# A change to a kernel

A Trainium2 kernel in Tile for eight cores. Each change is traced through the code before it is run; then its result is given, and at the end why.

## The inputs

From the reference program:

~~~python
D_MODEL = 1024
BATCH = 1
SEQ = 512
DEPTH = 1
ATTN_HEADS = 8
ATTN_KV_HEADS = 2
ATTN_GROUP = ATTN_HEADS // ATTN_KV_HEADS
HEAD_DIM = 64
WINDOW = 128
BLOCK = 128
NUM_BUCKETS = 32
MAX_DISTANCE = 128
GLA_HEADS = 4
GLA_KEY_DIM = D_MODEL // 2
GLA_VAL_DIM = D_MODEL
GLA_HEAD_K = GLA_KEY_DIM // GLA_HEADS
GLA_HEAD_V = GLA_VAL_DIM // GLA_HEADS
GLA_GATE_RANK = 16
GLA_GATE_TAU = 16.0
GLA_CHUNK = 64
D_FF = -(-8 * D_MODEL // (3 * 256)) * 256
PLE_DIM = 256
EPS = 1e-6
SPLITS = (ATTN_HEADS * HEAD_DIM, ATTN_KV_HEADS * HEAD_DIM, ATTN_KV_HEADS * HEAD_DIM,
          GLA_KEY_DIM, GLA_KEY_DIM, GLA_VAL_DIM, GLA_GATE_RANK, GLA_VAL_DIM,
          D_MODEL, D_MODEL)
D_IN = (ATTN_HEADS * HEAD_DIM + 2 * ATTN_KV_HEADS * HEAD_DIM + 2 * GLA_KEY_DIM
        + 2 * GLA_VAL_DIM + GLA_GATE_RANK + 2 * D_MODEL)
kernel_name = "hybrid_swa_gla_gated_merge"
_first_inputs = setup_float32
_narrow_inputs = setup_float32
~~~

The reference program's inputs, by name, type and shape, before any split over the cores:

~~~text
x: bfloat16 [1, 512, 1024]
p: bfloat16 [1, 1, 512, 256]
w_in: bfloat16 [1, 1024, 5904]
w_gk2: bfloat16 [1, 16, 512]
b_gk: bfloat16 [1, 512]
sinks: bfloat16 [1, 8]
rel_table: bfloat16 [32, 8]
w_proj_attn: bfloat16 [1, 512, 1024]
w_proj_gla: bfloat16 [1, 1024, 1024]
gla_norm: bfloat16 [1, 256]
w_out: bfloat16 [1, 1024, 1024]
norm_mix: bfloat16 [1, 1024]
norm_ffn: bfloat16 [1, 1024]
w_ffn_in: bfloat16 [1, 1024, 5632]
w_ffn_out: bfloat16 [1, 2816, 1024]
norm_ple: bfloat16 [1, 1024]
w_ple_gate: bfloat16 [1, 1024, 1024]
w_ple: bfloat16 [1, 256, 1024]
norm_final: bfloat16 [1024]
~~~

## The kernel

This version passes the check below.

~~~python
import contextlib
import math
import numpy as np
import ml_dtypes
import concourse.bass as bass
from concourse import mybir
from concourse.libnrt import ArmIdentity, logical_to_physical_core_id
from concourse.kernels.custom_comms.operand import get_peer_info
BF = mybir.dt.bfloat16
F32 = mybir.dt.float32
U16 = mybir.dt.uint16
ACT = mybir.ActivationFunctionType
ALU = mybir.AluOpType
POOL = mybir.EngineType.Pool
GROUPS = [list(range(8))]
ALL = ("core_a", "core_b", "hbm")
TG = ("core_a", "core_b")
LN_EXP = "natural_log_exp_and_others"
EXP_TANH = "exp_and_others"
RSQRT = "abs_reciprocal_sqrt_and_small"
SILU_TANH = "silu_and_others"
D = 1024
S = 512
EPS = 1e-6
ZMIN = -160.0
FF = 1408
EXT = 384
WINDOW = 4
def input_shard_spec():
    return {
        "p": (None, None, TG, None),
        "w_gk2": (None, None, TG),
        "b_gk": (None, TG),
        "sinks": (None, ALL),
        "rel_table": (None, ALL),
        "w_proj_attn": (None, None, "hbm"),
        "w_proj_gla": (None, None, "hbm"),
        "w_out": (None, "hbm", None),
        "w_ffn_out": (None, "hbm", None),
        "w_ple_gate": (None, None, "hbm"),
        "w_ple": (None, None, "hbm"),
        "norm_final": ("hbm",),
    }
def _bucket(dist):
    if dist < 16:
        return dist
    large = 16 + int(np.float32(np.log(np.float32(dist / 16.0))) / np.float32(math.log(8.0)) * np.float32(16))
    return min(large, 31)
def _onehot():
    t = np.zeros((33, EXT), dtype=np.float32)
    for m in range(EXT):
        dist = 255 - m
        if 0 <= dist < 128:
            t[_bucket(dist), m] = -1.0
        else:
            t[32, m] = 1e30
    return t.astype(ml_dtypes.bfloat16)
def kernel(tc, ins, outs):
    nc = tc.nc
    V, A, PE, G, SP = nc.vector, nc.scalar, nc.tensor, nc.gpsimd, nc.sync
    out = outs[0]
    c_onehot = nc.inline_tensor(_onehot(), name="c_onehot")
    with contextlib.ExitStack() as stk:
        sb = stk.enter_context(tc.sbuf_pool(name="sb", bufs=1))
        rot = stk.enter_context(tc.sbuf_pool(name="rot", bufs=2))
        dr = stk.enter_context(tc.tile_pool(name="dr", bufs=1, space=bass.MemoryType.DRAM))
        pp = stk.enter_context(tc.psum_pool(name="pp", bufs=1))
        stk.enter_context(tc.manual_schedule())
        def T(shape, dt, name):
            return sb.tile(shape, dt, name=name)
        BANKS = {"mm": 4, "acc": 2, "tr": 2}
        def bank(tag="mm", dt=F32, name=None):
            return pp.tile([128, 512 if dt == F32 else 1024], dt, tag=tag, bufs=BANKS[tag], name=name or tag)
        early_cm = tc.sbuf_pool(name="early", bufs=1)
        early = early_cm.__enter__()
        def E(shape, dt, name):
            return early.tile(shape, dt, name=name)
        loads = []
        def wload(dst, src, after=None):
            d = SP.dma_start(out=dst, in_=src)
            for dep in ([loads[-WINDOW]] if len(loads) >= WINDOW else []) + ([after] if after else []):
                tc.add_manual_dep(
                    d.ins, dep.ins.name,
                    mybir.DependencyInfo(mybir.DependencyClass.Sync, mybir.DependencyReason.DATA), reason="load window",
                )
            loads.append(d)
        def rsqrt(dst, src):
            A.activation(dst, src, ACT.Abs_reciprocal_sqrt, bias=epst[:])
        def pow_rsqrt(dst, src):
            G.tensor_tensor(dst, src, neghalf[:], ALU.pow)
        x_sb = E([128, 4, D], BF, "x_sb")
        xr = ins["x"][0].rearrange("(t p) d -> p t d", p=128)
        vecA = E([9, 128], BF, "vecA")
        tab = E([32, 1], BF, "tab")
        onehot = E([33, EXT], BF, "onehot")
        w_gk = E([128, 8, 16], BF, "w_gk")
        w_gk2 = E([16, 128], BF, "w_gk2")
        win = ins["w_in"][0].rearrange("(k p) n -> p k n", p=128)
        A.dma_start(out=vecA[0:8, :], in_=ins["norm_mix"][0].rearrange("(k p) -> k p", p=128))
        for t in range(4):
            SP.dma_start(out=x_sb[:, t, :], in_=xr[:, t, :])
        A.preload_act_table_set(LN_EXP)
        zero = T([128, 512], BF, "zero")
        V.memset(zero[:], 0.0)
        epst = T([128, 1], F32, "epst")
        V.memset(epst[:], EPS)
        neghalf = T([128, 1], F32, "neghalf")
        G.memset(neghalf[:], -0.5)
        ident = T([128, 128], BF, "ident")
        G.memset(ident[:], 0.0)
        G.affine_select(out=ident[:], in_=ident[:], compare_op=ALU.not_equal, fill=1.0, base=0, pattern=[[-1, 128]], channel_multiplier=1)
        tabx = E([33, 128], BF, "tabx")
        G.dma_start(out=tab[:], in_=ins["rel_table"][:, :])
        G.dma_start(out=onehot[:], in_=c_onehot[:])
        G.dma_start(out=w_gk2[:], in_=ins["w_gk2"][0])
        G.dma_start(out=vecA[8:9, :], in_=ins["b_gk"][:, :])
        sink_b = E([128, 1], BF, "sink_b")
        G.dma_start(out=sink_b[:], in_=ins["sinks"][0].partition_broadcast(128))
        G.memset(tabx[32:33, :], 1.0)
        mask = E([128, 256], BF, "mask")
        dT = E([128, 512], BF, "dT")
        G.memset(dT[:], 0.0)
        G.memset(mask[:], 1.0)
        G.affine_select(out=mask[:], in_=mask[:], compare_op=ALU.is_ge, fill=0.0, base=0, pattern=[[0, 2], [1, 128]], channel_multiplier=-1)
        G.tensor_copy(tabx[0:32, :], tab[:].to_broadcast([32, 128]))
        sink = E([128, 1], F32, "sink")
        nsink = E([128, 1], F32, "nsink")
        G.tensor_copy(sink[:], sink_b[:])
        G.tensor_scalar(nsink[:], sink[:], -1.0, None, ALU.mult)
        def warmup(n):
            ps = bank("mm", name="warm")
            for _ in range(n):
                PE.matmul(ps[:], lhsT=zero[:, 0:128], rhs=zero[:], start=True, stop=True)
        SP.dma_start(out=w_gk[:], in_=win[:, :, 2816:2832])
        pid = SP.partition_id()
        hh = SP.snap(pid // 2)
        par = SP.snap(pid % 2)
        kvh = SP.snap(pid // 4)
        def wcols(dst, start, n):
            wload(dst, win[:, :, bass.ds(start, n)])
        w_qk = E([128, 8, 128], BF, "w_qk")
        w_kg = E([128, 8, 128], BF, "w_kg")
        w_qg = E([128, 8, 128], BF, "w_qg")
        w_tm = E([128, 8, 320], BF, "w_tm")
        w_gt = E([128, 8, 2, 128], BF, "w_gt")
        wcols(w_kg[:], 1280 + hh * 128, 128)
        wcols(w_qg[:], 768 + hh * 128, 128)
        wcols(w_qk[:, :, 0:64], pid * 64, 64)
        wcols(w_qk[:, :, 64:128], 512 + kvh * 64, 64)
        wcols(w_tm[:, :, 0:128], 1792 + pid * 128, 128)
        wcols(w_tm[:, :, 128:192], 640 + kvh * 64, 64)
        wcols(w_tm[:, :, 192:320], 2832 + pid * 128, 128)
        vecB = E([18, 128], BF, "vecB")
        SP.dma_start(out=vecB[0:8, :], in_=ins["norm_ffn"][0].rearrange("(k p) -> k p", p=128))
        SP.dma_start(out=vecB[8:16, :], in_=ins["norm_ple"][0].rearrange("(k p) -> k p", p=128))
        SP.dma_start(out=vecB[16:18, :], in_=ins["gla_norm"][0].rearrange("(k p) -> k p", p=128))
        w_pa = T([128, 4, 512], BF, "w_pa")
        w_pg = T([128, 8, 512], BF, "w_pg")
        p_sb = T([128, 256], BF, "p_sb")
        w_pl = T([128, 2, 512], BF, "w_pl")
        w_o = T([128, 4, D], BF, "w_o")
        w1 = T([128, 8, 2 * FF], BF, "w1")
        nf = T([128, 512], BF, "nf")
        for g in range(2):
            for w in range(2):
                wcols(w_gt[:, :, g, w * 64 : w * 64 + 64], 3856 + 1024 * g + 512 * w + pid * 64, 64)
        wpa_r = ins["w_proj_attn"][0].rearrange("(r p) n -> p r n", p=128)
        for h in range(2):
            wload(w_pa[:, 2 * h : 2 * h + 2, :], wpa_r[:, 2 * h : 2 * h + 2, :])
        wload(p_sb[:], ins["p"][0, 0])
        wload(w_pl[:], ins["w_ple"][0].rearrange("(k p) n -> p k n", p=128))
        wpg_r = ins["w_proj_gla"][0].rearrange("(r p) n -> p r n", p=128)
        for h in range(4):
            wload(w_pg[:, 2 * h : 2 * h + 2, :], wpg_r[:, 2 * h : 2 * h + 2, :])
        wo_r = ins["w_out"][0].rearrange("(k p) n -> p k n", p=128)
        w1r = ins["w_ffn_in"][0].rearrange("(k p) n -> p k n", p=128)
        CH = [(0, 512), (512, 512), (1024, 384)]
        send_a = T([128, 8, 64], BF, "send_a")
        recv_a = T([128, 8, 64], BF, "recv_a")
        send_g = T([128, 8, 65], F32, "send_g")
        recv_g = T([128, 8, 65], F32, "recv_g")
        send_gate = [T([128, 8, 64], BF, f"send_gate{g}") for g in range(2)]
        recv_gate = [T([128, 8, 64], BF, f"recv_gate{g}") for g in range(2)]
        warmup(4)
        psx = [[bank("tr", BF), bank("tr", BF)], [bank("acc", BF), bank("acc", BF)]]
        def xT(t):
            for k in range(8):
                o = (k % 4) * 256 + (t % 2) * 128
                PE.transpose(psx[t // 2][k // 4][:, o : o + 128], x_sb[:, t, k * 128 : k * 128 + 128], ident[:])
        hT = E([128, 8, S], BF, "hT")
        vecTA = E([128, 8], F32, "vecTA")
        bgk = E([128, 1], F32, "bgk")
        def xev(tp, then=None):
            for k in range(4):
                if k == 1 and then:
                    then()
                for eng, kk in ((V, k), (A, k + 4)):
                    src = psx[tp][kk // 4][:, k * 256 : k * 256 + 256]
                    dst = hT[:, kk, tp * 256 : tp * 256 + 256]
                    if eng is V:
                        V.tensor_scalar(dst, src, vecTA[:, kk : kk + 1], None, ALU.mult)
                    else:
                        A.activation(dst, src, ACT.Copy, scale=vecTA[:, kk : kk + 1])
        ssq = E([128, 4], F32, "ssq")
        rsx = E([128, 4], F32, "rsx")
        rsh = E([128, 4], F32, "rsh")
        hilo = E([128, 4, 2], BF, "hilo")
        def ssq_act(t):
            junk = rot.tile([128, D], BF, tag="junk", bufs=1, name="junk")
            A.activation(junk[:], x_sb[:, t, :], ACT.Square, scale=1.0 / 32.0, accum_out=ssq[:, t : t + 1])
        def ssq_dve(t):
            junk = rot.tile([128, D], BF, tag="junkv", bufs=1, name="junkv")
            V.tensor_tensor_reduce(
                out=junk[:], in0=x_sb[:, t, :], in1=x_sb[:, t, :], scale=1.0 / D, scalar=0.0,
                op0=ALU.mult, op1=ALU.add, accum_out=ssq[:, t : t + 1],
            )
        psv = bank("mm", BF)
        PE.transpose(psv[:, 0:8], vecA[0:8, :], ident[0:8, 0:8])
        V.tensor_copy(vecTA[:], psv[:, 0:8])
        xT(0)
        ssq_act(0)
        xT(1)
        ssq_dve(1)
        ssq_act(2)
        xev(0)
        xT(2)
        xT(3)
        pse = bank("mm")
        PE.matmul(pse[:, 0:EXT], lhsT=tabx[:], rhs=onehot[:], start=True, stop=True)
        ssq_dve(3)
        A.activation(rsx[:], ssq[:], ACT.Ln, bias=epst[:])
        xev(1, lambda: A.activation(rsx[:], rsx[:], ACT.Exp, scale=-0.5))
        psb = bank("tr", BF)
        PE.transpose(psb[:, 0:9], vecA[:], ident[0:9, 0:9])
        psk = [bank("mm", name="psk"), bank("tr", name="psk")]
        pskg = bank("mm")
        def half(tp, w, ps, ks=range(8)):
            for k in ks:
                c = slice(tp * 256, tp * 256 + 256)
                PE.matmul(ps, lhsT=w[:, k, :], rhs=hT[:, k, c], start=k == 0, stop=k == 7)
        half(0, w_gk, psk[0][0:16, 0:256])
        half(0, w_kg, pskg[:, 0:256], range(0, 4))
        V.tensor_copy(hilo[:, :, 0], rsx[:])
        V.tensor_tensor(hilo[:, :, 1], rsx[:], hilo[:, :, 0], ALU.subtract)
        V.tensor_scalar(rsh[:], rsx[:], 0.5, None, ALU.mult)
        gkT = E([16, S], BF, "gkT")
        psr = bank("mm")
        half(1, w_gk, psk[1][0:16, 0:256], range(0, 4))
        for t in range(4):
            for i in range(2):
                PE.matmul(psr[:, t * 128 : t * 128 + 128], lhsT=hilo[:, t, i : i + 1].to_broadcast([128, 128]), rhs=ident[:], start=i == 0, stop=i == 1)
        half(1, w_gk, psk[1][0:16, 0:256], range(4, 8))
        V.tensor_copy(bgk[:], psb[:, 8:9])
        for tp in range(2):
            V.tensor_copy(gkT[:, tp * 256 : tp * 256 + 256], psk[tp][0:16, 0:256])
        half(0, w_kg, pskg[:, 0:256], range(4, 8))
        rsB = E([128, S], F32, "rsB")
        A.activation(rsB[:], psr[:], ACT.Copy)
        def projT(w, ks, ps):
            for k in ks:
                PE.matmul(ps[:], lhsT=w[:, k, :], rhs=hT[:, k, :], start=k == 0, stop=k == 7)
        psz = bank("mm")
        PE.matmul(psz[:], lhsT=w_gk2[:], rhs=gkT[:], start=True, stop=True)
        half(1, w_kg, pskg[:, 256:512])
        ext = E([128, EXT], BF, "ext")
        scr = dr.tile([128 * EXT], BF, name="scr")
        gpid = G.partition_id()
        ghh = G.snap(gpid // 2)
        rso_h = T([128, 1], F32, "rso_h")
        G.tensor_copy(rso_h[:], rsh[:, bass.ds(ghh, 1)])
        x_own = T([128, D], BF, "x_own")
        G.tensor_copy(x_own[:], x_sb[:, bass.ds(ghh, 1), :].rearrange("p t d -> p (t d)"))
        nbias = E([128, 256], BF, "nbias")
        sap = scr[:]
        zc = rot.tile([128, S], F32, tag="dd", bufs=7, name="zc")
        V.tensor_tensor(zc[:], psz[:], rsB[:], ALU.mult)
        az = E([128, S], F32, "az")
        A.activation(az[:], zc[:], ACT.Abs, bias=bgk[:])
        A.activation(az[:], az[:], ACT.Exp, scale=-1.0)
        A.activation(az[:], az[:], ACT.Ln, bias=1.0)
        A.preload_act_table_set(EXP_TANH)
        zd = E([128, S], F32, "zd")
        kgT = E([128, S], BF, "kgT")
        qgT = E([128, S], BF, "qgT")
        qaT = E([64, S], BF, "qaT")
        kaT = E([64, S], BF, "kaT")
        gc = E([128, S], F32, "gc")
        V.tensor_scalar(zd[:], zc[:], bgk[:], ZMIN, ALU.add, ALU.max)
        V.tensor_copy(ext[:], pse[:, 0:EXT])
        V.tensor_tensor(kgT[:], pskg[:], rsB[:], ALU.mult)
        V.tensor_scalar(zd[:], zd[:], 0.0, None, ALU.min)
        V.tensor_tensor_scan(gc[:], zd[:], az[:], 0.0, ALU.add, ALU.subtract)
        G.dma_start(out=scr[:].rearrange("(p n) -> p n", p=128), in_=ext[:])
        psqg = bank("mm")
        projT(w_qg, range(8), psqg)
        psq = bank("mm")
        projT(w_qk, range(8), psq)
        def gdiff(h, eng):
            nb = S // (2 * h)
            gv = gc[:].rearrange("p (b two h) -> p b two h", two=2, h=h)
            dd = rot.tile([128, S], F32, tag="dd", bufs=7, name="dd")
            dv = dd[:].rearrange("p (b two h) -> p b two h", two=2, h=h)
            ref = gv[:, :, 0, h - 1 : h].to_broadcast([128, nb, h])
            eng.tensor_tensor(dv[:, :, 0, :], ref, gv[:, :, 0, :], ALU.subtract)
            eng.tensor_tensor(dv[:, :, 1, :], gv[:, :, 1, :], ref, ALU.subtract)
            return dd
        def gexp(dd, h, scale=1.0 / 16.0):
            ee = rot.tile([128, S], BF, tag="ee", bufs=3, name="ee")
            A.activation(ee[:], dd[:], ACT.Exp, scale=scale)
            return ee
        def gmul(ee, h):
            f = E([128, S], BF, f"f{h}")
            fv = f[:].rearrange("p (b two h) -> p b two h", two=2, h=h)
            ev = ee[:].rearrange("p (b two h) -> p b two h", two=2, h=h)
            kv = kgT[:].rearrange("p (b two h) -> p b two h", two=2, h=h)
            qv = qgT[:].rearrange("p (b two h) -> p b two h", two=2, h=h)
            V.tensor_tensor(fv[:, :, 0, :], ev[:, :, 0, :], kv[:, :, 0, :], ALU.mult)
            V.tensor_tensor(fv[:, :, 1, :], ev[:, :, 1, :], qv[:, :, 1, :], ALU.mult)
            return f
        gv16 = gc[:].rearrange("p (b h) -> p b h", h=16)
        dd0 = rot.tile([128, S], F32, tag="dd", bufs=7, name="dd0")
        V.tensor_tensor(dd0[:].rearrange("p (b h) -> p b h", h=16), gv16, gv16[:, :, 7:8].to_broadcast([128, 32, 16]), ALU.subtract)
        dd256 = gdiff(256, G)
        dd128 = gdiff(128, G)
        dd64 = gdiff(64, G)
        G.dma_start(out=nbias[:], in_=bass.AP(tensor=sap.tensor, offset=sap.offset + 127, ap=[[EXT - 1, 128], [1, 256]]))
        dd32 = gdiff(32, G)
        dd16 = gdiff(16, V)
        V.scalar_tensor_tensor(qgT[:], psqg[:], 128.0 ** -0.5, rsB[:], ALU.mult, ALU.mult)
        fq = E([128, S], BF, "fq")
        fk = E([128, S], BF, "fk")
        A.activation(fq[:], dd0[:], ACT.Exp, scale=1.0 / 16.0)
        A.activation(fk[:], dd0[:], ACT.Exp, scale=-1.0 / 16.0)
        ns = E([128, 4, 256], F32, "ns")
        nm = E([128, 4], F32, "nm")
        rsum = E([128, 4], F32, "rsum")
        es = E([128, 4], F32, "es")
        rden = E([128, 4], F32, "rden")
        pr = E([128, 4, 256], BF, "pr")
        prT = E([128, 8, 128], BF, "prT")
        va = E([128, 4, 192], BF, "va")
        so = E([128, 4, 128], F32, "so")
        def tm(t):
            ps = bank("acc" if t < 2 else "tr")
            for k in range(8):
                PE.matmul(ps[:, 0:192], lhsT=hT[:, k, t * 128 : t * 128 + 128], rhs=w_tm[:, k, 0:192], start=k == 0, stop=k == 7)
            A.activation(va[:, t, :], ps[:, 0:192], ACT.Copy, scale=rsx[:, t : t + 1])
        pss = [None] * 4
        def score(n):
            lo = 128 if n == 0 else 0
            pss[n] = pss[n - 2][:, 256:512] if n > 1 else bank("tr")
            PE.matmul(pss[n][:, lo:256], lhsT=qaT[:, n * 128 : n * 128 + 128], rhs=kaT[:, (n - 1) * 128 + lo : (n + 1) * 128], start=True, stop=True)
        def soft(n):
            lo = 128 if n == 0 else 0
            V.tensor_tensor_reduce(
                out=ns[:, n, lo:256], in0=pss[n][:, lo:256], in1=nbias[:, lo:256], scale=1.0, scalar=nsink[:],
                op0=ALU.add, op1=ALU.min, accum_out=nm[:, n : n + 1],
            )
            A.activation(pr[:, n, lo:256], ns[:, n, lo:256], ACT.Exp, bias=nm[:, n : n + 1], scale=-1.0, accum_out=rsum[:, n : n + 1])
        ee16 = gexp(dd16, 16)
        V.tensor_tensor(fk[:], fk[:], kgT[:], ALU.mult)
        V.tensor_tensor(fq[:], fq[:], qgT[:], ALU.mult)
        f16 = gmul(ee16, 16)
        ee256 = gexp(dd256, 256)
        f256 = gmul(ee256, 256)
        ee128 = gexp(dd128, 128)
        tm(0)
        f128 = gmul(ee128, 128)
        V.scalar_tensor_tensor(qaT[:], psq[0:64, :], -0.125, rsB[0:64, :], ALU.mult, ALU.mult)
        tm(1)
        ee64 = gexp(dd64, 64)
        f64 = gmul(ee64, 64)
        V.tensor_tensor(kaT[:], psq[64:128, :], rsB[64:128, :], ALU.mult)
        tm(2)
        ee32 = gexp(dd32, 32)
        f32_ = gmul(ee32, 32)
        tm(3)
        def og(half):
            ps = bank("mm")
            for t in (2 * half, 2 * half + 1):
                o = (t % 2) * 128
                for k in range(8):
                    PE.matmul(ps[:, o : o + 128], lhsT=hT[:, k, t * 128 : t * 128 + 128], rhs=w_tm[:, k, 192:320], start=k == 0, stop=k == 7)
            e = rot.tile([128, 2, 128], F32, tag="oge", name="oge")
            for t in (2 * half, 2 * half + 1):
                A.activation(e[:, t % 2, :], ps[:, (t % 2) * 128 : (t % 2) * 128 + 128], ACT.Tanh, scale=rsh[:, t : t + 1])
            hs = slice(2 * half, 2 * half + 2)
            V.scalar_tensor_tensor(so[:, hs, :], e[:], 1.0, ps[:, 0:256].rearrange("p (i n) -> p i n", i=2), ALU.add, ALU.mult)
        og(0)
        og(1)
        sga = T([128, 512], BF, "sga")
        sgg = T([128, 512], BF, "sgg")
        ps_gate = []
        def gate_mm(g, ts, ks=range(8)):
            for t in ts:
                for k in ks:
                    PE.matmul(ps_gate[g][:, t * 128 : t * 128 + 128], lhsT=hT[:, k, t * 128 : t * 128 + 128], rhs=w_gt[:, k, g, :], start=k == 0, stop=k == 7)
        col = stk.enter_context(contextlib.ExitStack())
        cc = col.enter_context(tc.collective(replica_groups=GROUPS, shared_outs=[recv_a[:], recv_g[:], recv_gate[0][:], recv_gate[1][:]], sems=4, stream="ea"))
        sem_a, sem_g, sem_ga, sem_gg = cc.sems
        aT = E([128, 4, 4, 128], BF, "aT")
        for n in range(4):
            score(n)
        ps1 = bank("mm", name="ps1")
        for b in range(2):
            PE.matmul(ps1[:, b * 128 : b * 128 + 128], lhsT=f128[:, 256 * b : 256 * b + 128], rhs=f128[:, 256 * b + 128 : 256 * b + 256], start=True, stop=True)
        ps2 = bank("mm", name="ps2")
        for j in range(2):
            PE.matmul(ps2[:, j * 256 : j * 256 + 256], lhsT=f256[:, j * 128 : j * 128 + 128], rhs=f256[:, 256:512], start=True, stop=True)
        A.activation(aT[:].rearrange("p j i n -> p (j i) n")[:, 1:12:10, :], ps1[:, 0:256].rearrange("p (a n) -> p a n", a=2), ACT.Copy)
        A.activation(aT[:, 0:2, 2:4, :], ps2[:].rearrange("p (j i t) -> p j i t", j=2, i=2), ACT.Copy)
        for n in range(4):
            soft(n)
        for jp in range(2):
            psd = bank("mm", name="psd")
            for j in (2 * jp, 2 * jp + 1):
                b = 128 * j
                d = 128 * (j % 2)
                PE.matmul(psd[:, d : d + 128], lhsT=fk[:, b : b + 128], rhs=fq[:, b : b + 128], start=True, stop=True)
                for c in range(4):
                    o = 32 * c
                    PE.matmul(psd[o : o + 16, d + o + 16 : d + o + 32], lhsT=f16[:, b + o : b + o + 16], rhs=f16[:, b + o + 16 : b + o + 32], start=True, stop=True)
                for c in range(2):
                    o = 64 * c
                    PE.matmul(psd[o : o + 32, d + o + 32 : d + o + 64], lhsT=f32_[:, b + o : b + o + 32], rhs=f32_[:, b + o + 32 : b + o + 64], start=True, stop=True)
                PE.matmul(psd[0:64, d + 64 : d + 128], lhsT=f64[:, b : b + 64], rhs=f64[:, b + 64 : b + 128], start=True, stop=True)
            V.copy_predicated(dT[:, jp * 256 : jp * 256 + 256], mask[:, 0:256].bitcast(U16), psd[:, 0:256])
        V.tensor_scalar(es[:], nm[:], sink[:], None, ALU.add)
        A.activation(es[:], es[:], ACT.Exp)
        ps_gate.append(bank("mm", name="ps_ga"))
        gate_mm(0, range(0, 1))
        sgd = send_g[:, :, 0:64].bitcast(BF).rearrange("p (t w) n -> p t w n", w=2)
        sgw = send_g[:].rearrange("p (t w) n -> p t w n", w=2)
        pog = [bank("acc"), bank("acc"), bank("mm", name="pog"), bank("mm", name="pog")]
        for i in range(4):
            for j in range(i + 1):
                lhs = dT[:, i * 128 : i * 128 + 128] if j == i else aT[:, j, i, :]
                PE.matmul(pog[i][:, 0:128], lhsT=lhs, rhs=va[:, j, 0:128], start=j == 0, stop=j == i)
        def gated(i):
            V.scalar_tensor_tensor(sgd[:, i, 0, :], pog[i][:, 0:128], rsx[:, i : i + 1], so[:, i, :], ALU.mult, ALU.mult)
        def square(i):
            junk = rot.tile([128, 128], BF, tag="junk2", name="junk2")
            A.activation(junk[:], pog[i][:, 0:128], ACT.Square, scale=1.0 / 16.0, accum_out=send_g[:, 2 * i, 64:65])
        gated(0)
        square(1)
        square(0)
        gated(1)
        G.tensor_copy(sgd[:, 0:2, 1, :], sgd[:, 0:2, 0, :])
        gated(2)
        square(3)
        square(2)
        gated(3)
        A.preload_act_table_set(RSQRT)
        V.tensor_tensor(es[:], es[:], rsum[:], ALU.add)
        V.tensor_copy(sgd[:, 2:4, 1, :], sgd[:, 2:4, 0, :])
        V.reciprocal(rden[:], es[:])
        sent_g = V.tensor_copy(sgw[:, :, 1, 64], sgw[:, :, 0, 64])
        inc_g = cc.remote_dma_broadcast_einops(recv_g[:], send_g[:], remote_sem=sem_g, rearrange="R P S F -> S P R F")
        for h in range(4):
            wload(w_o[:, h : h + 1, :], wo_r[:, h : h + 1, :])
        w1seq = [(ci, base, slice(2 * h, 2 * h + 2)) for ci in range(3) for base in (0, FF) for h in range(4)]
        for n in (13, 12, 6):
            ci, base, ks = w1seq[n]
            w1seq[n : n + 1] = [(ci, base, slice(k, k + 1)) for k in range(ks.start, ks.stop)]
        def w1load(n, after=None):
            for _ in range(n):
                ci, base, ks = w1seq.pop(0)
                off, m = CH[ci]
                wload(w1[:, ks, base + off : base + off + m], w1r[:, ks, bass.ds(par * FF + 2 * base + off, m)], after)
                after = None
        w1load(2)
        w1load(2, sent_g)
        pst = bank("tr", BF)
        for n in range(4):
            for j in range(2):
                if n == 0 and j == 0:
                    continue
                PE.transpose(pst[:, (2 * n + j) * 128 : (2 * n + j + 1) * 128], pr[:, n, j * 128 : j * 128 + 128], ident[:])
        V.tensor_copy(prT[:, 1:8, :], pst[:, 128:1024].rearrange("p (a b) -> p a b", b=128))
        pw = T([128, 512], BF, "pw")
        pT = T([128, 256], BF, "pT")
        psB = bank("tr", BF)
        PE.transpose(psB[:, 0:18], vecB[:], ident[0:18, 0:18])
        gate_mm(0, range(1, 3))
        gate_mm(0, range(3, 4), range(3))
        pso = bank("mm")
        for n in range(4):
            for i in range(1 if n == 0 else 0, 2):
                PE.matmul(pso[:, n * 64 : n * 64 + 64], lhsT=prT[:, 2 * n + i, :], rhs=va[:, n - 1 + i, 128:192], start=(i == 0 or n == 0), stop=i == 1)
        gate_mm(0, range(3, 4), range(3, 8))
        A.activation(send_gate[0][:].rearrange("p r n -> p (r n)"), ps_gate[0][:], ACT.Copy)
        sav = send_a[:].rearrange("p (t w) n -> p t w n", w=2)
        for w in range(2):
            sent_a = V.tensor_tensor(
                sav[:, :, w, :], pso[:, 0:256].rearrange("p (t n) -> p t n", t=4),
                rden[:].unsqueeze(2).to_broadcast([128, 4, 64]), ALU.mult,
            )
        inc_a = cc.remote_dma_broadcast_einops(recv_a[:], send_a[:], remote_sem=sem_a, rearrange="R P S F -> S P R F")
        w1load(3, sent_a)
        inc_ga = cc.remote_dma_broadcast_einops(recv_gate[0][:], send_gate[0][:], remote_sem=sem_ga, rearrange="R P S F -> S P R F")
        ps_gate.append(bank("acc", name="ps_gg"))
        gate_mm(1, range(3))
        cc.wait_inc(sem_g, inc_g, acquire=[recv_g[:]])
        cc.wait_inc(sem_a, inc_a, acquire=[recv_a[:]])
        vecTB = T([128, 18], F32, "vecTB")
        V.tensor_copy(vecTB[:, 0:16], psB[:, 0:16])
        V.tensor_scalar(vecTB[:, 16:18], psB[:, 16:18], 0.5, None, ALU.mult)
        rg = T([128, 4], F32, "rg")
        rgv = recv_g[:].rearrange("p (h w) n -> p h w n", w=2)
        rgd = recv_g[:, :, 0:64].bitcast(BF)
        V.tensor_tensor(rg[:], rgv[:, :, 0, 64], rgv[:, :, 1, 64], ALU.add)
        rsqrt(rg[:], rg[:])
        dg = T([128, 4, 128], BF, "dg")
        for h in range(4):
            if h < 3:
                V.tensor_scalar(dg[:, h, :], ident[:], rg[:, h : h + 1], None, ALU.mult)
            else:
                A.activation(dg[:, h, :], ident[:], ACT.Copy, scale=rg[:, h : h + 1])
        A.preload_act_table_set(SILU_TANH)
        pot = [bank("mm", name="pot") for _ in range(2)]
        for w in range(2):
            for h in range(4):
                PE.matmul(pot[w][:, h * 128 : h * 128 + 128], lhsT=rgd[:, 2 * h + w, :], rhs=dg[:, h, :], start=True, stop=True)
        ogT = T([128, 2, 4, 128], BF, "ogT")
        oaT = T([128, 512], BF, "oaT")
        potv = [p[:].rearrange("p (h n) -> p h n", h=4) for p in pot]
        for hs in (slice(0, 2), slice(2, 4)):
            V.tensor_scalar(ogT[:, 0, hs, :], potv[0][:, hs, :], vecTB[:, 16:17], None, ALU.mult)
        og_last = A.activation(ogT[:, 1, :, :], potv[1], ACT.Copy, scale=vecTB[:, 17:18])
        pst = bank("tr", BF)
        rav = recv_a[:].rearrange("p r n -> p (r n)")
        for k in range(4):
            PE.transpose(pst[:, k * 128 : k * 128 + 128], rav[:, k * 128 : k * 128 + 128], ident[:])
        V.tensor_copy(oaT[:], pst[:, 0:512])
        gate_mm(1, range(3, 4))
        A.activation(send_gate[1][:].rearrange("p r n -> p (r n)"), ps_gate[1][:], ACT.Copy)
        w1load(7, og_last)
        inc_gg = cc.remote_dma_broadcast_einops(recv_gate[1][:], send_gate[1][:], remote_sem=sem_gg, rearrange="R P S F -> S P R F")
        cc.wait_inc(sem_ga, inc_ga, acquire=[recv_gate[0][:]])
        cc.wait_inc(sem_gg, inc_gg, acquire=[recv_gate[1][:]])
        col.close()
        early_cm.__exit__(None, None, None)
        late = stk.enter_context(tc.tile_pool(name="late", bufs=1, reuse_waits="tile"))
        def L(shape, dt, name):
            return late.tile(shape, dt, name=name)
        w2 = L([128, 11, D], BF, "w2")
        w2r = ins["w_ffn_out"][0].rearrange("(k p) n -> p k n", p=128)
        w_pgt = L([128, 8, 512], BF, "w_pgt")
        wpgt_r = ins["w_ple_gate"][0].rearrange("(k p) n -> p k n", p=128)
        send_1 = L([128, D], BF, "send_1")
        recv_1 = L([128, D], BF, "recv_1")
        send_2 = L([128, D], BF, "send_2")
        recv_2 = L([128, D], BF, "recv_2")
        send_f = L([128, 259], F32, "send_f")
        A.activation(sga[:], recv_gate[0][:].rearrange("p r n -> p (r n)"), ACT.Tanh, scale=rso_h[:])
        A.activation(sgg[:], recv_gate[1][:].rearrange("p r n -> p (r n)"), ACT.Tanh, scale=rso_h[:])
        ya = rot.tile([128, 512], BF, tag="sg", name="ya")
        yg = rot.tile([128, 512], BF, tag="sg", name="yg")
        mT = L([128, 512], BF, "mT")
        psg = [bank("mm", name="psg") for _ in range(2)]
        CS = [slice(0, 256), slice(256, 512)]
        def project_gla(w, c, hs):
            for h in hs:
                PE.matmul(psg[c][:, 0:256], lhsT=ogT[:, w, h, :], rhs=w_pg[:, 2 * h + w, CS[c]], start=(w, h) == (0, 0), stop=(w, h) == (1, 3))
        for c in range(2):
            project_gla(0, c, (0, 1))
        psa = bank("acc", name="psa")
        for k in range(4):
            PE.matmul(psa[:], lhsT=oaT[:, k * 128 : k * 128 + 128], rhs=w_pa[:, k, :], start=k == 0, stop=k == 3)
        V.scalar_tensor_tensor(ya[:], sga[:], 1.0, psa[:], ALU.add, ALU.mult)
        for c in range(2):
            project_gla(0, c, (2, 3))
        for c in range(2):
            project_gla(1, c, range(4))
            V.scalar_tensor_tensor(yg[:, CS[c]], sgg[:, CS[c]], 1.0, psg[c][:, 0:256], ALU.add, ALU.mult)
        ps_o = [bank("acc"), bank("acc")]
        def out_proj(h, k):
            PE.matmul(ps_o[h][:], lhsT=mT[:, k * 128 : k * 128 + 128], rhs=w_o[:, k, HALF[h]], start=k == 0, stop=k == 3)
        HALF = [slice(0, 512), slice(512, 1024)]
        pst = [bank("tr") for _ in range(2)]
        for c in range(2):
            for k in range(2):
                for i, y in enumerate((ya, yg)):
                    o = c * 256 + k * 128
                    PE.matmul(pst[c][:, k * 128 : k * 128 + 128], lhsT=y[:, o : o + 128], rhs=ident[:], start=i == 0, stop=i == 1)
            if c == 0:
                A.activation(mT[:, CS[c]], pst[c][:, 0:256], ACT.Copy, scale=0.5)
            else:
                V.tensor_scalar(mT[:, CS[c]], pst[c][:, 0:256], 0.5, None, ALU.mult)
        pst_p = bank("mm", BF, name="pst_p")
        for k in range(2):
            PE.transpose(pst_p[:, k * 128 : k * 128 + 128], p_sb[:, k * 128 : k * 128 + 128], ident[:])
        A.activation(pT[:], pst_p[:, 0:256], ACT.Copy)
        for h in range(2):
            for k in range(4):
                out_proj(h, k)
        def peer_arms(cc, parts):
            for arm in tc.SwitchCoreId([POOL], n=128):
                me = arm.logical % 8
                peer = ArmIdentity(logical_to_physical_core_id(arm.logical - me + (me ^ 1)), n=128)
                m = get_peer_info(arm.pa, peer.pa).peer_dma_mask
                assert bin(m).count("1") == 16
                for dst, src, sem in parts:
                    cc.remote_dma(dst, src, remote_sem=sem, pid=peer.pa.pnc, routing_id=peer.pa.rid, dma_engine_mask=m)
        recv_f = L([128, 8, 260], F32, "recv_f")
        x1 = L([128, D], BF, "x1")
        t1 = L([128, D], BF, "t1")
        with tc.collective(replica_groups=GROUPS, shared_outs=[recv_1[:]], sems=2, stream="e1") as cc:
            w1load(1, A.activation(send_1[:, HALF[0]], ps_o[0][:], ACT.Copy))
            A.activation(send_1[:, HALF[1]], ps_o[1][:], ACT.Copy)
            t1_first = V.tensor_tensor(t1[:, HALF[0]], ps_o[0][:], x_own[:, HALF[0]], ALU.add)
            w1load(len(w1seq), t1_first)
            for h in range(2):
                for f in range(0, 11, 2):
                    g = min(f + 2, 11)
                    wload(w2[:, f:g, HALF[h]], w2r[:, f:g, HALF[h]])
            def pgt_load(hs, after=None):
                for h in hs:
                    wload(w_pgt[:, 2 * h : 2 * h + 2, :], wpgt_r[:, 2 * h : 2 * h + 2, :], after)
                    after = None
            pgt_load(range(0, 1))
            peer_arms(cc, [(recv_1[:, HALF[h]], send_1[:, HALF[h]], cc.sems[h]) for h in range(2)])
            for h in range(2):
                cc.wait_inc(cc.sems[h], 16, acquire=[recv_1[:, HALF[h]]])
        ps_pw = bank("mm", name="ps_pw")
        for k in range(2):
            PE.matmul(ps_pw[:], lhsT=pT[:, k * 128 : k * 128 + 128], rhs=w_pl[:, k, :], start=k == 0, stop=k == 1)
        warmup(2)
        def join(t, recv, b, h):
            V.tensor_tensor(b[:, HALF[h]], t[:, HALF[h]], recv[:, HALF[h]], ALU.add)
        def bT(b, hx, k0, k1, gain_col, eng, mid=None):
            pst = bank("tr", BF)
            for k in range(k0, k1):
                PE.transpose(pst[:, (k - k0) * 128 : (k - k0 + 1) * 128], b[:, k * 128 : k * 128 + 128], ident[:])
            g = gain_col
            if eng is A:
                for k in range(k0, k1):
                    A.activation(hx[:, k, :], pst[:, (k - k0) * 128 : (k - k0 + 1) * 128], ACT.Copy, scale=vecTB[:, g + k : g + k + 1])
            else:
                for a in range(k0, k1, 2):
                    b2 = min(a + 2, k1)
                    if mid and a > k0:
                        mid()
                    V.tensor_tensor(
                        hx[:, a:b2, :], pst[:, (a - k0) * 128 : (b2 - k0) * 128].rearrange("p (k n) -> p k n", n=128),
                        vecTB[:, g + a : g + b2].unsqueeze(2).to_broadcast([128, b2 - a, 128]), ALU.mult,
                    )
        def sumsq(b, cols, acc, scale=1.0 / 32.0):
            junk = rot.tile([128, D], BF, tag="junk", bufs=1, name="junk")
            n = cols.stop - cols.start
            A.activation(junk[:, 0:n], b[:, cols], ACT.Square, scale=scale, accum_out=acc)
        def sumsq_v(b, cols, acc):
            junk = rot.tile([128, D], BF, tag="junkv", bufs=1, name="junkv")
            n = cols.stop - cols.start
            V.tensor_tensor_reduce(
                out=junk[:, 0:n], in0=b[:, cols], in1=b[:, cols], scale=4.0 / D, scalar=0.0,
                op0=ALU.mult, op1=ALU.add, accum_out=acc,
            )
        h1 = L([128, 8, 128], BF, "h1")
        r1 = L([128, 1], F32, "r1")
        for c in (slice(0, 256), slice(256, 512)):
            V.tensor_tensor(x1[:, c], t1[:, c], recv_1[:, c], ALU.add)
        V.tensor_tensor(t1[:, HALF[1]], ps_o[1][:], x_own[:, HALF[1]], ALU.add)
        bT(x1, h1, 0, 2, 0, A)
        bT(x1, h1, 2, 4, 0, A)
        join(t1, recv_1, x1, 1)
        sumsq(x1, slice(0, D), r1[:])
        G.tensor_scalar(r1[:], r1[:], EPS, None, ALU.add)
        pow_rsqrt(r1[:], r1[:])
        at = L([128, FF], BF, "at")
        r1hl = L([128, 2], BF, "r1hl")
        r1B = L([128, 128], F32, "r1B")
        A.activation(pw[:], ps_pw[:], ACT.Copy, scale=0.5)
        def glu(ci, mid=None):
            off, n = CH[ci]
            ps = [bank("mm", name="pg"), bank("mm", name="pu")]
            def mm(j, c, k, whole=False):
                first, last = (c == 0, c == n // 128 - 1) if whole else (True, True)
                o = off + FF * j + c * 128
                PE.matmul(ps[j][:, c * 128 : c * 128 + 128], lhsT=w1[:, k, o : o + 128], rhs=h1[:, k, :], start=k == 0 and first, stop=k == 7 and last)
            if mid:
                for k in range(8):
                    if k == 2:
                        mid()
                    for c in range(n // 128):
                        mm(0, c, k, whole=True)
                V.tensor_copy(r1hl[:, 0:1], r1[:])
                V.tensor_tensor(r1hl[:, 1:2], r1[:], r1hl[:, 0:1], ALU.subtract)
            for j in range(1 if mid else 0, 2):
                for c in range(n // 128):
                    for k in range(8):
                        mm(j, c, k)
            if mid:
                psr1 = bank("tr")
                for i in range(2):
                    PE.matmul(psr1[:, 0:128], lhsT=r1hl[:, i : i + 1].to_broadcast([128, 128]), rhs=ident[:], start=i == 0, stop=i == 1)
                A.activation(r1B[:], psr1[:, 0:128], ACT.Copy)
            def v3(ap):
                return ap.rearrange("p (c n) -> p c n", n=128)
            rb = r1B[:].unsqueeze(1).to_broadcast([128, n // 128, 128])
            sg = rot.tile([128, 512], F32, tag="sg", name="sg")
            s = sg[:, 0:n]
            V.tensor_tensor(v3(s), v3(ps[0][:, 0:n]), rb, ALU.mult)
            A.activation(s, s, ACT.Silu)
            V.tensor_tensor(at[:, off : off + n], ps[1][:, 0:n], s, ALU.mult)
        ps_2 = [bank("acc"), bank("acc")]
        PIECE = [slice(0, 512), slice(512, 896), slice(896, 1024)]
        def ps_piece(i):
            return ps_2[i][:, 0 : PIECE[i].stop - PIECE[i].start]
        def down(i, fs):
            for f in fs:
                PE.matmul(ps_piece(i), lhsT=at[:, f * 128 : f * 128 + 128], rhs=w2[:, f, PIECE[i]], start=f == 0, stop=f == 10)
        x2 = L([128, D], BF, "x2")
        t2 = L([128, D], BF, "t2")
        glu(0, lambda: bT(x1, h1, 4, 8, 0, V))
        glu(1)
        glu(2)
        down(0, range(0, 4))
        h2 = L([128, 8, 128], BF, "h2")
        q2 = L([128, 4], F32, "q2")
        G.memset(q2[:, 3:4], 4 * EPS)
        G.memset(recv_f[:], 0.5 * EPS)
        rh = L([128, 1], F32, "rh")
        xp = L([128, 512], BF, "xp")
        vpar = V.snap(V.partition_id() % 2)
        def join2(i):
            V.tensor_tensor(x2[:, PIECE[i]], t2[:, PIECE[i]], recv_2[:, PIECE[i]], ALU.add)
        FC = [slice(0, 128), slice(128, 320), slice(320, 512)]
        W = [c.stop - c.start for c in FC]
        ps_p = [bank("mm", name="ps_p") for _ in range(2)]
        def ple(c, ks):
            for k in ks:
                PE.matmul(ps_p[c][:, 0 : W[c]], lhsT=h2[:, k, :], rhs=w_pgt[:, k, FC[c]], start=k == 0, stop=k == 6)
        with tc.collective(replica_groups=GROUPS, shared_outs=[recv_2[:]], sems=3, stream="e2") as cc:
            ps_2.append(bank("mm", name="ps_2c"))
            down(0, range(4, 11))
            pgt_load(range(1, 3), A.activation(send_2[:, PIECE[0]], ps_piece(0), ACT.Copy, scale=r1[:]))
            for i in (1, 2):
                down(i, range(0, 11))
                fin = A.activation(send_2[:, PIECE[i]], ps_piece(i), ACT.Copy, scale=r1[:])
                if i == 1:
                    pgt_load(range(3, 4), fin)
            wload(nf[:], ins["norm_final"][:].partition_broadcast(128), fin)
            peer_arms(cc, [(recv_2[:, c], send_2[:, c], cc.sems[i]) for i, c in enumerate(PIECE)])
            for i in range(3):
                cc.wait_inc(cc.sems[i], 16, acquire=[recv_2[:, PIECE[i]]])
            def add_x1(i):
                V.scalar_tensor_tensor(t2[:, PIECE[i]], ps_piece(i), r1[:], x1[:, PIECE[i]], ALU.mult, ALU.add)
            add_x1(0)
            join2(0)
            add_x1(1)
            bT(x2, h2, 0, 2, 8, V)
            bT(x2, h2, 2, 4, 8, A)
            sumsq(x2, PIECE[0], q2[:, 0:1], 1.0 / 16.0)
            add_x1(2)
            join2(1)
            sumsq(x2, PIECE[1], q2[:, 1:2], 1.0 / 16.0)
            join2(2)
            sumsq_v(x2, PIECE[2], q2[:, 2:3])
            ps_p.append(bank("acc", name="ps_p2"))
            ple(0, range(0, 4))
            ple(1, range(0, 2))
            bT(x2, h2, 4, 7, 8, V, lambda: V.tensor_reduce(rh[:], q2[:], axis=mybir.AxisListType.X, op=ALU.add))
            bT(x2, h2, 7, 8, 8, A)
            ple(1, range(2, 4))
            ple(2, range(0, 4))
        for c in range(3):
            ple(c, (4, 5, 7, 6))
        pow_rsqrt(rh[:], rh[:])
        V.tensor_tensor(xp[:], pw[:], x2[:, bass.ds(vpar * 512, 512)], ALU.add)
        th = [L([128, n], BF, f"th{c}") for c, n in enumerate(W)]
        x3 = [L([128, n], BF, f"x3{c}") for c, n in enumerate(W)]
        send_fb = send_f[:].bitcast(BF)
        with tc.collective(replica_groups=GROUPS, shared_outs=[recv_f[:]], sems=4, stream="ef") as cc:
            for c in range(3):
                A.activation(th[c][:], ps_p[c][:, 0 : W[c]], ACT.Tanh, scale=rh[:])
            def v_mul(c):
                V.tensor_tensor(th[c][:], th[c][:], pw[:, FC[c]], ALU.mult)
            def v_add(c):
                V.tensor_tensor(x3[c][:], th[c][:], xp[:, FC[c]], ALU.add)
                junk = rot.tile([128, D], BF, tag="junk", bufs=1, name="junk")
                A.activation(junk[:, 0 : W[c]], x3[c][:], ACT.Square, scale=1.0 / 32.0, accum_out=send_f[:, 256 + c : 257 + c])
            def v_gain(c):
                (G if c == 0 else V).tensor_tensor(send_fb[:, FC[c]], x3[c][:], nf[:, FC[c]], ALU.mult)
            for op, c in ((v_mul, 0), (v_add, 0), (v_mul, 1), (v_gain, 0), (v_add, 1), (v_mul, 2), (v_add, 2), (v_gain, 1), (v_gain, 2)):
                op(c)
            V.tensor_copy(recv_f[:, 0, 256:259], send_f[:, 256:259])
            spacer = L([128, 259], F32, "spacer")
            def gather(sending, waits):
                for arm in tc.SwitchCoreId([POOL], n=128):
                    me = arm.logical % 8
                    if me and sending:
                        root = ArmIdentity(logical_to_physical_core_id(arm.logical - me), n=128)
                        m = get_peer_info(arm.pa, root.pa).peer_dma_mask
                        for i, part in enumerate(PARTS[me // 2]):
                            if i == 1 and me >= 4:
                                G.tensor_copy(spacer[:], send_f[:])
                            cc.remote_dma(recv_f[:, me, part], send_f[:, part], remote_sem=cc.sems[me // 2], pid=root.pa.pnc, routing_id=root.pa.rid, dma_engine_mask=m)
                    elif me == 0:
                        if sending:
                            cc.wait_entry_barrier(synchronizes=[])
                        for g in waits:
                            tot = 0
                            for r in range(2 * g, 2 * g + 2):
                                if r:
                                    src = ArmIdentity(logical_to_physical_core_id(arm.logical + r), n=128)
                                    tot += bin(get_peer_info(src.pa, arm.pa).peer_dma_mask).count("1")
                            cc.wait_inc(cc.sems[g], len(PARTS[g]) * tot, acquire=[recv_f[:, 2 * g : 2 * g + 2, :]])
            PARTS = [[slice(0, 64), slice(64, 160), slice(160, 259)]] * 2 + [[slice(0, 64), slice(64, 259)]] * 2
            gather(True, range(4))
        A.preload_act_table_set(RSQRT)
        rf = L([128, 4], F32, "rf")
        rq = recv_f[:].rearrange("p (t w) n -> p t w n", w=2)
        ot = [L([128, D], BF, f"ot{t}") for t in range(4)]
        def finish(t, ws, issuer):
            c = slice(512 * ws.start, 512 * ws.stop)
            o = ot[t][:, c].rearrange("p (w n) -> p w n", n=512)
            i = recv_f[:].bitcast(BF)[:, 2 * t + ws.start : 2 * t + ws.stop, 0:512]
            if t == 0 and ws.stop == 1:
                i = send_fb[:, 0:512].unsqueeze(1)
            V.tensor_scalar(o, i, rf[:, t : t + 1], None, ALU.mult)
            issuer.dma_start(out=out[0, t * 128 : t * 128 + 128, c], in_=ot[t][:, c])
        def inv_rms(t):
            ts = slice(t, t + 1)
            n = 260 if t == 0 else 259
            V.tensor_reduce(rf[:, ts], rq[:, ts, :, 256:n], axis=mybir.AxisListType.XY, op=ALU.add)
            (pow_rsqrt if t == 0 else rsqrt)(rf[:, ts], rf[:, ts])
        inv_rms(0)
        inv_rms(1)
        finish(0, slice(0, 1), SP)
        finish(0, slice(1, 2), SP)
        inv_rms(2)
        finish(1, slice(0, 2), SP)
        inv_rms(3)
        finish(2, slice(0, 2), SP)
        finish(3, slice(0, 2), A)
~~~

## The check

Each version is built for the chip and then run in the instruction-level simulator with its race detector on. The run must end, and the outputs must be finite and agree with the reference within bounds. A version can fail by a data race, a semaphore race, a deadlock, NaN or inf, wrong values, a read of memory that it has not written, or a refusal by the build. The simulator fills memory that was never written with NaN and refuses most reads of bytes that still belong to an earlier tile. Tile gives a tile its slot at its first write; tiles of one tag take their slots in the order in which the code first writes them, while other ready work may be reordered; a deadlock over slots is found when the kernel is built. The race detector takes semaphore waits and drains, with what follows from them, as order. Queue order serves between TensorE's matmuls and transposes, except in the row-tile case below; on another engine it does not order a compute instruction's write after an earlier compute instruction's read, whatever the distance. It also counts as data races, when nothing orders them, two engines on one PSUM bank and 32-partition quadrant, reads included; two matmuls from different row tiles of one tiling mode into one bank and quadrant; and two Pool instructions in which different Q7 cores both read or both write the same 16 partitions, the cores being counted from each operand's start partition. A wait on an engine's compute instruction covers its earlier compute instructions. Most reads of SBUF or PSUM bytes last written under another tensor's name are refused, padding included.

## Change 1, to the kernel above

~~~diff
--- before.py
+++ after.py
@@ -719,7 +719,6 @@
         h2 = L([128, 8, 128], BF, "h2")
         q2 = L([128, 4], F32, "q2")
         G.memset(q2[:, 3:4], 4 * EPS)
-        G.memset(recv_f[:], 0.5 * EPS)
         rh = L([128, 1], F32, "rh")
         xp = L([128, 512], BF, "xp")
         vpar = V.snap(V.partition_id() % 2)
@@ -778,11 +777,17 @@
                 V.tensor_tensor(th[c][:], th[c][:], pw[:, FC[c]], ALU.mult)
             def v_add(c):
                 V.tensor_tensor(x3[c][:], th[c][:], xp[:, FC[c]], ALU.add)
-                junk = rot.tile([128, D], BF, tag="junk", bufs=1, name="junk")
-                A.activation(junk[:, 0 : W[c]], x3[c][:], ACT.Square, scale=1.0 / 32.0, accum_out=send_f[:, 256 + c : 257 + c])
+                junk = rot.tile([128, D], BF, tag="junkv" if c == 2 else "junk", bufs=1, name="junk")
+                if c == 2:
+                    V.tensor_tensor_reduce(
+                        out=junk[:, 0 : W[c]], in0=x3[c][:], in1=x3[c][:], scale=1.0 / D, scalar=0.0,
+                        op0=ALU.mult, op1=ALU.add, accum_out=send_f[:, 256 + c : 257 + c],
+                    )
+                else:
+                    A.activation(junk[:, 0 : W[c]], x3[c][:], ACT.Square, scale=1.0 / 32.0, accum_out=send_f[:, 256 + c : 257 + c])
             def v_gain(c):
-                (G if c == 0 else V).tensor_tensor(send_fb[:, FC[c]], x3[c][:], nf[:, FC[c]], ALU.mult)
-            for op, c in ((v_mul, 0), (v_add, 0), (v_mul, 1), (v_gain, 0), (v_add, 1), (v_mul, 2), (v_add, 2), (v_gain, 1), (v_gain, 2)):
+                (V if c == 2 else G).tensor_tensor(send_fb[:, FC[c]], x3[c][:], nf[:, FC[c]], ALU.mult)
+            for op, c in ((v_mul, 0), (v_add, 0), (v_mul, 1), (v_gain, 0), (v_add, 1), (v_gain, 1), (v_mul, 2), (v_add, 2), (v_gain, 2)):
                 op(c)
             V.tensor_copy(recv_f[:, 0, 256:259], send_f[:, 256:259])
             spacer = L([128, 259], F32, "spacer")
@@ -822,12 +827,11 @@
             issuer.dma_start(out=out[0, t * 128 : t * 128 + 128, c], in_=ot[t][:, c])
         def inv_rms(t):
             ts = slice(t, t + 1)
-            n = 260 if t == 0 else 259
-            V.tensor_reduce(rf[:, ts], rq[:, ts, :, 256:n], axis=mybir.AxisListType.XY, op=ALU.add)
-            (pow_rsqrt if t == 0 else rsqrt)(rf[:, ts], rf[:, ts])
+            V.tensor_reduce(rf[:, ts], rq[:, ts, :, 256:259], axis=mybir.AxisListType.XY, op=ALU.add)
+            rsqrt(rf[:, ts], rf[:, ts])
         inv_rms(0)
+        finish(0, slice(0, 1), SP)
         inv_rms(1)
-        finish(0, slice(0, 1), SP)
         finish(0, slice(1, 2), SP)
         inv_rms(2)
         finish(1, slice(0, 2), SP)
~~~

### Trace

1. The hunks, in order.
 - Hunk 1 deletes `G.memset(recv_f[:], 0.5 * EPS)`. It touches `recv_f`, `[128, 8, 260]` F32, 8320 bytes a partition, in pool `late`.
 - Hunk 2a: `v_add(2)` computes its sum of squares with `V.tensor_tensor_reduce` into tag `junkv`, `accum_out` at `send_f[:, 258:259]`. Chunks 0 and 1 stay on ScalarE.
 - Hunk 2b: `v_gain` goes to Pool for chunks 0 and 1 and to VectorE for chunk 2.
 - Hunk 2c: `v_gain(1)` moves ahead of `v_mul(2)`.
 - Hunk 3a: `inv_rms` reads columns 256:259 for every t, and takes `rsqrt` for t = 0 too.
 - Hunk 3b: `finish(0, slice(0, 1), SP)` moves before `inv_rms(1)`.

2. Hunk 3a, values. Before, t = 0 summed columns 256:260 of rows 0 and 1. Column 259 held 0.5 * EPS in each row, so the sum carried EPS and `pow_rsqrt` needed no bias. Now t = 0 sums 2 rows of 3 columns, and `rsqrt` adds `bias=epst[:]`, with `V.memset(epst[:], EPS)`. EPS enters once either way. `Abs_reciprocal_sqrt` is the function already used for t = 1..3, with its set preloaded by `A.preload_act_table_set(RSQRT)` just above. `neghalf` is still written and still used for `r1` and `rh`. The arithmetic agrees.

3. Hunk 2a, values and operands. Square with scale 1/32 gives x²/1024. The new form multiplies x·x by 1.0 / D = 1/1024 and adds from 0.0. The same mean part results. `x3[2]` is `[128, 192]` BF, W[2] = 192, and both inputs start at partition 0, so the two-SBUF-input quadrant hang described by the Trainium skill's VectorE page does not apply. `junk[:, 0:192]` lies inside a `[128, D]` tile.
 Tag `junkv` has one slot, and its previous holder is the junk of `sumsq_v(x2, PIECE[2], ...)`. Could the new holder never get the slot? That holder has only one accessor, an earlier VectorE instruction that does not depend on the new one, so it is released. Tag `junk` now rotates over chunks 0 and 1 only. No cycle.

4. Hunks 2b and 2c. Pool's `v_gain(1)` reads `x3[1]` (written by `v_add(1)`, immediately before it) and `nf[:, 128:320]` (from `wload(nf[:], ...)`), and writes `send_fb[:, 128:320]`, which is F32 columns 64:160 of `send_f`. Chunk 0 covers columns 0:64 and chunk 2 covers 160:256. Statistics sit at 256, 257 and 258. No byte ranges overlap.
 Both Pool multiplies start at partition 0 with 128 partitions, so each Q7 core stays on its own 16 partitions. All operands are SBUF, legal for Pool. Tile draws the semaphores from these writers to `cc.remote_dma(recv_f[:, me, part], send_f[:, part], ...)`. The parts 0:64, 64:160, 160:259 (or 64:259) begin on chunk boundaries and each is fully written: 160:256 by VectorE's gain, 256:259 by three accumulators. Closed by those slices.

5. Hunk 2a against the copy `V.tensor_copy(recv_f[:, 0, 256:259], send_f[:, 256:259])`. It reads columns 256 and 257 from ScalarE and 258 from VectorE. The same-engine read after write needs a semaphore by the Trainium skill's VectorE page; Tile tracks the read-after-write and emits it. Closed.

6. Hunk 3b. `finish(0, slice(0, 1), SP)` replaces its input with `send_fb[:, 0:512].unsqueeze(1)` and scales by `rf[:, 0:1]`, set by `inv_rms(0)` just before. It does not need `inv_rms(1)`. It writes `ot[0]` columns 0:512; the other half is written by the later call. The move only reorders independent work.

7. Hunk 1 on core 0. Who writes each byte that is read?
 - Row 0, columns 256:259: the VectorE copy of step 5. Row 0, columns 0:256: not read, because of the `send_fb` substitution.
 - Rows 1..7, columns 0:259: remote DMAs, whose parts cover 0:259 with no gap.
 - Column 259: no longer read by any line, since `inv_rms` stops at 259 and `finish` reads bf16 0:512, which is F32 0:256.
 Waits: g = 0 expects row 1 only, `len(PARTS[0]) * tot` = 3 × 16 = 48 if that peer mask has 16 bits; g = 1 expects rows 2 and 3. These lines are unchanged. `acquire=[recv_f[:, 2 * g : 2 * g + 2, :]]` places the reads behind the waits. Core 0 is complete without the memset.

8. Hunk 1 on core 1. The sender arm is `if me and sending`: for me = 1 it executes three `remote_dma` calls into the root's `recv_f[:, 1, part]`. `pid=root.pa.pnc` makes core 0 the destination. The arm has no `wait_inc`. No arm anywhere sends into core 1's `recv_f`.
 After `gather(True, range(4))` the tail is outside `SwitchCoreId`, so every core executes `inv_rms(0)`, `finish(0, ...)` and the rest. Does core 1 read anything of its own `recv_f` that it has written? Its only local write is now row 0, columns 256:259. `inv_rms(0)` on core 1 reads `rq[:, 0:1, :, 256:259]`, rows 0 and 1. Row 1, columns 256:259 has no writer on this core. The deleted memset wrote all 8 × 260 columns on every core, so it was more than the EPS in column 259: it was the only initialisation for cores 1..7. `shared_outs=[recv_f[:]]` is a declaration, and no printed line shows it storing data.

9. The middle and last trips on such cores. Core 4 has the same single local write; `inv_rms(2)` reads rows 4 and 5, and `finish(2, ...)` reads 1024 bf16 elements from those rows, all without a writer. Core 7, t = 3, rows 6 and 7: the same. Seven cores meet the fault, first at `inv_rms(0)`.

10. What do those bytes hold? `late` opens after `early_cm.__exit__(None, None, None)`, so it may take over that space. Approximate size of `early`: `x_sb` 8192, `hT` 8192, the projection weights 15360, the F32 `[128, S]` tiles `rsB`, `az`, `zd`, `gc` 8192, `ns` 4096, `aT` 4096, `f*`, `fq`, `fk` 7168, plus others, about 73 KB.
 In `late`, `w2` 22528, `w_pgt` 8192, four send/receive tiles 8192, `send_f` 1036 and `mT` 1024 make about 41 KB; if everything first written before `recv_f` precedes it, its start is near 60 KB and its end near 68 KB. Stacked from the same base, either position lies within the old `early` span. The bytes were thus last written under another tile's name, which the simulator refuses. Were the location fresh instead, the bytes would be NaN, and still a read of unwritten memory.

11. Could Tile's view save it? The trace contains the acquire in core 0's arm, so the dependency tracking sees a writer, and the build need not object. At run time core 1 does not take that arm. The fault therefore belongs to the run and not to the build.

12. Weighing. Steps 2 to 6 close: values, slots, engines and ordering of the moved work hold. Step 8 does not close, and it does not depend on the schedule: cores 1..7 reduce over `recv_f` row 1 with no writer left. The forecast is a refused read of bytes that still belong to an earlier tile, at `inv_rms(0)` on a non-root core; NaN in the output is the less likely form of the same fault.

Verdict before the run: it reads memory that it has not written, or goes out of bounds (chance of passing: 12 in 100).

### Result

The version read memory that it had not written, or went out of bounds.

~~~text
concourse.bass_interp.WorkerFailure: Worker process crashed during simulation: 2 (exit code 1), 4 (exit code 1), 5 (exit code 1), 6 (exit code 1)
Worker 2 raised RuntimeError: Attempt to read data for sbuf tensor recv_f_838 (id: 121) accessed memory that's potentially conflicting with
- zd_349 (line 77, id: 62)
(The other workers' errors are in this exception's `raised`, and on stderr.)
~~~

## Trying a fix

Steps 8 and 10 found it: on worker 2 the refused tensor `recv_f_838` (id 121) overlaps `zd_349` (line 77, id 62), an `early` tile, and hunk 1 deleted the only full write there. Cores 1..7 need an initial write of `recv_f`; its value need no longer carry EPS.

~~~diff
--- before.py
+++ after.py
@@ -720,4 +720,5 @@
         q2 = L([128, 4], F32, "q2")
         G.memset(q2[:, 3:4], 4 * EPS)
+        G.memset(recv_f[:], 0.0)
         rh = L([128, 1], F32, "rh")
         xp = L([128, 512], BF, "xp")
~~~

The write gives all 8 rows an owner and finite bytes on every core, in its old place before the last collective, so remote writes stay behind it. Zeros stay finite under `rsqrt` with `bias=epst[:]`, and on core 0 every column read is overwritten. No space or count changes. The remaining risk is a fault in the moved gains or the `junkv` reduction that the refused read hid; steps 3 to 6 hold. Chance of passing: 91 in 100.

The patched version passed the check.

The pass confirms that a full write of `recv_f` removes the refusal and that no second fault shows; hunks 2 and 3 passed only together, and on a chip the patched version was not run. The patch only quiets the check: on core 0 no read depends on the zeros, and on the others they feed meaningless results. It gives up hunk 1's removal of that Pool write. The EPS column stays removed.

## Why change 1 failed

The deciding rule is the check's: most reads of bytes last written under another tile's name are refused. It applies on each core by itself, since all eight run `inv_rms` and `finish`, while every remote send into `recv_f` goes to core 0. `cc.wait_inc` in core 0's arm stores nothing; it declares a count to come. The message does not name the refused instruction; likely it is the `V.tensor_reduce` of `inv_rms(0)`, or another tail read.

Before the change, `G.memset(recv_f[:], 0.5 * EPS)` protected these reads on every core, beside bringing EPS into column 259 for t = 0. A chip would likely not be harmed by its absence (not run): core 0 has every byte it reads, while the others would read stale SBUF into outputs that, judging by the pass, are not compared.

The trace in hindsight. The forecast of the trace was right. Step 8 decided it: it followed the sender arm of core 1, found that no arm sends into its `recv_f`, and saw that the tail runs on every core.

The recounts hold: 8 × 260 × 4 = 8320 bytes, 3 × 16 = 48 for the first group if the mask has 16 bits, and about 73 KB for `early`.

Step 10 partly guessed at placement; the message settles that doubt, since `zd` is an `early` tile. Step 9's "Seven cores meet the fault" follows from the code, but the output lists only workers 2, 4, 5 and 6; the printed lines do not show how the others ended. The pass of the patched version agrees with steps 2 to 6, which found nothing wrong in hunks 2 and 3.

To carry over. When a change removes an initialising write of a buffer that remote sends fill on one core only, check which local writes remain on every other core that still runs the reads after the switch.
